# Gated linear attention layer and squared-ReLU MLP with RMS norms

A Trainium2 kernel in Tile, and a series of changes to it. Each change is traced through the code, then its result is given.

Each fp32 tile of the large weights is streamed by DMA into a `raw` tile and split into a high part on ScalarE and a remainder on VectorE, and three TensorE products of the parts make one multiplication. `natural` and `turned` compute the projections in PSUM banks, while `pump` slips scan, score and attention work from `side` between the steps. `out_group` computes the output projection in four groups of 512 columns; the pairs in `summed` use eight stored forms (four blocks and four sums) and collect part of the result in `comb`. The MLP follows in `up` and `down`, then the last norm. Tags in the pools `big`, `mid` and `wpool` reuse slots, and the framework orders accesses to a tile by dependencies, with `issue_after` adding queue order.

## The inputs

The reference program's inputs, by name, type and shape:

~~~text
x: float32 [1, 256, 2048]
gla_norm: float32 [1, 2048]
gla_w_in: float32 [1, 2048, 6160]
gla_w_gate_up: float32 [1, 16, 1024]
gla_b_gate: float32 [1, 1024]
gla_o_norm: float32 [1, 512]
gla_w_out: float32 [1, 2048, 2048]
s5_norm: float32 [0, 2048]
s5_w_in: float32 [0, 2048, 1024]
s5_lam_re: float32 [0, 64, 64]
s5_lam_im: float32 [0, 64, 64]
s5_log_dt: float32 [0, 64]
s5_b_re: float32 [0, 64, 64, 16]
s5_b_im: float32 [0, 64, 64, 16]
s5_c_re: float32 [0, 64, 16, 64]
s5_c_im: float32 [0, 64, 16, 64]
s5_d: float32 [0, 1024]
s5_w_out: float32 [0, 1024, 4096]
mlp_norm: float32 [1, 2048]
mlp_w_up: float32 [1, 2048, 8192]
mlp_w_down: float32 [1, 8192, 2048]
final_norm: float32 [2048]
~~~

## The kernel

This version passes the check below. Parts that the changes do not touch are left out, as marked.

~~~python
from collections import deque
from contextlib import ExitStack, contextmanager
import concourse.bass as bass
import concourse.tile as tile
from concourse import mybir
from concourse._compat import with_exitstack
from concourse.masks import make_identity
F32 = mybir.dt.float32
F32R = mybir.dt.float32r
AF = mybir.ActivationFunctionType
ALU = mybir.AluOpType
P = 128
T = 256
NT = T // P
D = 2048
KT = D // P
HEADS = 4
DK = 256
DV = 512
KEYW = HEADS * DK
RANK = 16
CHUNK = 64
GATE_TEMP = 16.0
HID = 8192
EPS = 1e-6
G = 1024
GT = 512
WMAX = G + RANK
SLOT = 1088
WRAP = 16
ROW = 320
CUT = 12
OFF = 48
EVEN = (5, 6)
MR = 2 * GT
ROUNDS = HID // MR
WARM = 8
FINE = 3
@with_exitstack
def tile_gla_mlp(ctx, tc, x, xt, cols, w_vg, w_in, w_gate, w_out, w_up, w_down, final_norm, out):
    nc = tc.nc
    const = ctx.enter_context(tc.tile_pool(name="const", bufs=1))
    big = ctx.enter_context(tc.tile_pool(name="big", bufs=2))
    mid = ctx.enter_context(tc.tile_pool(name="mid", bufs=1))
    wpool = ctx.enter_context(tc.tile_pool(name="wpool", bufs=5))
    tmp = ctx.enter_context(tc.tile_pool(name="tmp", bufs=2))
    st = ctx.enter_context(tc.tile_pool(name="st", bufs=3))
    psum = ctx.enter_context(tc.tile_pool(name="psum", bufs=1, space=bass.MemoryType.PSUM))
    dram = ctx.enter_context(tc.tile_pool(name="dram", bufs=1, space=bass.MemoryType.DRAM))
    acc_free, aux_free = deque(range(6)), deque([6, 7])
    def psum_bank(i, name="acc"):
        return psum.tile([P, 512], F32, tag=f"b{i}", name=name)
    def acc_banks(n):
        acc_free.rotate(-n)
        return [psum_bank(acc_free[k - n]) for k in range(n)]
    def aux_bank():
        aux_free.rotate(-1)
        return psum_bank(aux_free[-1], "aux")
    side, jobs = deque(), deque()
    def pump(n=1):
        with tc.issue_after(last_hi[0].ins), tc.issue_after(last_lo[0].ins):
            for _ in range(n):
                if side:
                    side.popleft()()
            if jobs:
                jobs.popleft()()
    def flush():
        while side:
            side.popleft()()
    last_mm, newest, ordered = [None], [None], [False]
    last_load, last_hi, last_lo, last_sum, last_end = [None], [None], [None], [None], [None]
    def copy_hi(to, raw):
        with ExitStack() as order:
            if last_end[0]:
                order.enter_context(tc.issue_after(last_end[0]))
            if ordered[0]:
                order.enter_context(tc.issue_after(last_hi[0].ins))
            last_hi[0] = nc.scalar.copy(to, raw)
    def slots():
        return [wpool.tile([P, SLOT], F32R, tag=i, name=i) for i in ("hi", "lo")]
    def parts(raw, n, to, pieces=None):
        hi, lo = to
        for s in (slice(*p) for p in pieces or [(0, n)]):
            copy_hi(hi[:, s], raw[:, s])
            with ExitStack() as order:
                if last_sum[0]:
                    order.enter_context(tc.issue_after(last_sum[0]))
                last_lo[0] = nc.vector.tensor_tensor(lo[:, s], raw[:, s], hi[:, s].bitcast(F32), op=ALU.subtract)
        return hi, lo
    n_raw = [None]
    def raw_tile():
        if n_raw[0] is not None:
            n_raw[0] += 1
            if n_raw[0] % 7 == 0:
                return wpool.tile([P, G], F32, tag="more", name="raw", bufs=1)
        return wpool.tile([P, WMAX], F32, tag="raw", name="raw", bufs=6)
    def weights(src, n, pieces=None, room=None, gap=None):
        to = room or slots()
        raw = raw_tile()
        loads, pieces = pieces or ([(0, n)], [(0, n)])
        for s in (slice(*p) for p in loads):
            dst = raw[:, s]
            if len(src.shape) == 3:
                dst = dst.rearrange("p (i c) -> p i c", i=2)
                with ExitStack() as order:
                    if n_raw[0] == 7:
                        order.enter_context(tc.issue_after(last_load[0].ins))
                    last_load[0] = nc.sync.dma_start(out=dst, in_=src)
                between = SLOT - OFF - 2 * GT if gap else 0
                to = [a[:, OFF - between : OFF + 2 * GT + between].rearrange("p (i c) -> p i c", i=2)[:, :, between:] for a in to]
                copy_hi(to[0], dst)
                with ExitStack() as order:
                    if last_sum[0]:
                        order.enter_context(tc.issue_after(last_sum[0]))
                    last_lo[0] = nc.vector.tensor_tensor(to[1], dst, to[0].bitcast(F32), op=ALU.subtract)
                return to
            else:
                last_load[0] = (nc.sync if last_load[0] else nc.scalar).dma_start(out=dst, in_=src[:, s])
        return parts(raw, n, to, pieces)
    def halves(o, x, w, first, last):
        n = w.shape[-1]
        for c in range(0, n, T) if n % T == 0 else (0,):
            m = slice(c, c + T) if n % T == 0 else slice(0, n)
            nc.tensor.matmul(o[:, m], x, w[:, m], start=first and c == 0, stop=last, skip_group_check=True)
    def natural(row, source, n, cuts, pumps=1, ahead=None, order=range(KT)):
        acc = acc_banks(NT * len(cuts))
        acc = [acc[t * len(cuts) : (t + 1) * len(cuts)] for t in range(NT)]
        for step, kt in enumerate(order):
            wh, wl = weights(source(kt), n, ahead and ahead(kt))
            terms = lambda t: [(row(kt, t)[x], (wh, wl)[y]) for x, y in ((0, 0), (0, 1), (1, 0))]
            if ahead and step == 0:
                for c, (lo, hi) in enumerate(cuts):
                    for i in (0, 2, 1):
                        for t in range(NT):
                            s, w = terms(t)[i]
                            halves(acc[t][c], s, w[:, lo:hi], i == 0, False)
            else:
                odd = [c for c, (lo, hi) in enumerate(cuts) if (hi - lo) % T]
                for group in ([c for c in range(len(cuts)) if c not in odd], odd):
                    for t in range(NT):
                        for i, (s, w) in enumerate(terms(t)):
                            for c in group:
                                lo, hi = cuts[c]
                                halves(acc[t][c], s, w[:, lo:hi], step == 0 and i == 0, step == KT - 1 and i == 2)
            if step < KT - 1:
                pump(pumps)
        return acc
    def pair_of(w, kp, c0, even):
        return weights(w[2 * kp * P : 2 * (kp + 1) * P, c0 : c0 + GT].rearrange("(i p) c -> p i c", p=P), 2 * GT, gap=kp in even)
    def turned(row, w, c0, even=(0,), acc=None):
        acc = acc or acc_banks(GT // P // 2)
        for kp in range(KT // 2):
            wh, wl = pair_of(w, kp, c0, even)
            for i in range(2):
                kt = 2 * kp + i
                ah, al = row(kt)
                for j in range(GT // P):
                    s = slice(j * P, (j + 1) * P)
                    o = acc[j // 2][:, j % 2 * T : (j % 2 + 1) * T]
                    for n, (u, m) in enumerate(((wh, ah), (wh, al), (wl, ah))):
                        nc.tensor.matmul(
                            o, u[:, i, s], m, start=kt == 0 and n == 0 and j % 2 == 0,
                            stop=kt == KT - 1 and n == 2, skip_group_check=True,
                        )
                if kt < KT - 1:
                    pump()
        return acc
    def weight_sums(u):
        nc.vector.tensor_tensor(u[:, 2], u[:, 0], u[:, 2], op=ALU.subtract)
        return nc.vector.tensor_tensor(u[:, 1::2], u[:, 1::2], u[:, 2:3].to_broadcast([P, 2, T]), op=ALU.subtract)
    MADE_OUT = ((1, 1), (1, 6), (2, 1), (2, 6), (3, 1), (3, 6))
    MADE_DOWN = ()
    MADE_AT = (1, 5, 19, 24, 36, 40)
    made = {}
    def make_sums(key, src):
        made[key] = dram.tile([2, P, G], F32, tag=f"made{len(made)}", name="made")
        raw, to = [], []
        def high():
# ... lines 179 to 182 left out
            nc.vector.tensor_tensor(u[:, 0], u[:, 0], u[:, 1], op=ALU.add)
            weight_sums(u)
            to.extend(slots())
            nc.scalar.copy(to[0][:, :G], raw[0])
            nc.gpsimd.dma_start(out=made[key][0], in_=to[0][:, :G].bitcast(F32))
        def low():
            nc.vector.tensor_tensor(to[1][:, :G], raw[0], to[0][:, :G].bitcast(F32), op=ALU.subtract)
            nc.gpsimd.dma_start(out=made[key][1], in_=to[1][:, :G].bitcast(F32))
        return high, low
    def make_all():
        pair = lambda w, c0, g: w[c0 : c0 + 2 * P, g * GT : (g + 1) * GT].rearrange("(i p) c -> p i c", p=P)
        todo = [make_sums((None, g, kp), pair(w_out, 2 * kp * P, g)) for g, kp in MADE_OUT]
        todo += [make_sums((ROUNDS - 1, g, kp), pair(w_down, (ROUNDS - 1) * MR + 2 * kp * P, g)) for g, kp in MADE_DOWN]
        jobs.extend([lambda: None] * 3 * (KT - 1))
        for at, (high, low) in zip(MADE_AT, todo):
            jobs[at], jobs[at + 1] = high, low
    HALF = [(0, 512), (512, 1024)]
    def even_at(a, b):
        order = [kt for kt in range(KT) if kt not in EVEN]
        order.insert(a, EVEN[0])
        order.insert(b, EVEN[1])
        return order
    def rows(w, c0, n=G, r0=0):
        return lambda kt: w[r0 + kt * P : r0 + (kt + 1) * P, c0 : c0 + n]
    colt = const.tile([P, 44], F32, name="colt")
    nc.scalar.dma_start(out=colt, in_=cols)
    g1 = lambda kt: colt[:, kt : kt + 1]
    g2 = lambda kt: colt[:, KT + kt : KT + kt + 1]
    go = lambda i: colt[:, 2 * KT + i : 2 * KT + i + 1]
    bg = lambda i: colt[:, 2 * KT + 4 + i : 2 * KT + 5 + i]
    ones = const.tile([P, P], F32, name="ones")
    nc.vector.memset(ones, 1.0)
# ... lines 215 to 217 left out
    one = const.tile([P, 1], F32, name="one")
    nc.scalar.copy(one, ones[:, :1])
    ident = const.tile([P, P], F32, name="ident")
    make_identity(nc, ident)
    mhalf = const.tile([P, 33], F32, name="mhalf")[:, :1]
    nc.gpsimd.memset(mhalf, -0.5)
    zz = big.tile([P, 2, 8, T], F32, tag="C", name="zz")
    kab = big.tile([P, 2, 8, T], F32, tag="C", name="kab")
    xs = [
        [
            big.tile([P, n * ROW + 64], F32R, tag=k + i, name="x" + k, bufs=1)[:, OFF : OFF + n * ROW].rearrange("p (k t) -> p k t", t=ROW)
            for i in "hl"
        ]
        for k, n in (("A", CUT), ("E", KT - CUT))
    ]
    def x_row(kt, lo, hi):
        return [a[:, kt - CUT * (kt >= CUT), lo:hi] for a in xs[kt >= CUT]]
    stream_x = lambda kt: x_row(kt, WRAP, WRAP + T)
    xe_gt = mid.tile([P, 4 * T], F32R, tag="ee", name="xe_gt")
    xe = xe_gt[:, : 2 * T].rearrange("p (i k s) -> p i k s", i=2, k=2)
    def plain_x(kt, t):
        return x_row(kt, t * P, (t + 1) * P)
    def row_x(kt, t):
        if kt in EVEN and t == 0:
            return [xe[:, i, EVEN.index(kt)] for i in range(2)]
        return plain_x(kt, t)
    def wrap_input(part, lo, hi):
        h, l = (a[:, lo:hi] for a in xs[part])
        nc.scalar.copy(h[:, :, T : T + WRAP], h[:, :, :WRAP].bitcast(F32))
        nc.vector.tensor_copy(l[:, :, T : T + WRAP], l[:, :, :WRAP].bitcast(F32))
    def from_bank(dst, bank):
        b = bank.rearrange("p (i t) -> p i t", i=2)
        nc.scalar.copy(dst[:, :, WRAP:T], b[:, :, : T - WRAP])
        nc.vector.tensor_copy(dst[:, :, :WRAP], b[:, :, T - WRAP :])
    xv = xt.rearrange("p (kt t) -> p kt t", t=T)
    xr = zz.rearrange("p a b t -> p (a b) t")
    cuts = [(0, 512), (512, 768), (768, WMAX)]
    x_done = [0]
    x_loads = {0: 1, 1: 3, 3: 6, 6: 9, 9: 12, 12: KT}
    def input_tile(kt):
        if kt in x_loads:
            s = slice(x_done[0], x_loads[kt])
            with ExitStack() as order:
                if kt >= 7:
                    order.enter_context(tc.issue_after(last_load[0].ins))
                nc.sync.dma_start(out=xr[:, s, :], in_=xv[:, s, :])
            x_done[0] = x_loads[kt]
        with ExitStack() as order:
            if kt >= FINE:
                order.enter_context(tc.issue_after(last_hi[0].ins))
                order.enter_context(tc.issue_after(last_lo[0].ins))
            split_input(kt)
        pieces = [(0, 256), (256, 512), (512, WMAX)]
        return (pieces, pieces) if kt == 0 else ([(0, 512), (512, WMAX)], pieces) if kt == 1 else None
    def split_input(kt):
        if kt == KT - 1:
            wrap_input(0, 0, CUT)
        h, l = x_row(kt, 0, T)
        nc.scalar.activation(h, xr[:, kt, :], AF.Copy, scale=g1(kt))
        nc.vector.scalar_tensor_tensor(l, xr[:, kt, :], g1(kt), h.bitcast(F32), op0=ALU.mult, op1=ALU.subtract)
        if kt in EVEN:
            i = EVEN.index(kt)
            nc.scalar.copy(xe[:, 0, i], h[:, :P].bitcast(F32))
            nc.vector.tensor_copy(xe[:, 1, i], l[:, :P].bitcast(F32))
    h = const.tile([P, NT, D], F32, name="h")
    GR = 64 + RANK
    wgu = mid.tile([GR, KEYW], F32, tag="db", name="wgu")
    wgs = mid.tile([GR, KEYW + 64], F32R, tag="qt", name="wgs")[:, OFF : OFF + KEYW]
    r1 = const.tile([P, NT], F32, name="r1")
    r1k = const.tile([P, NT], F32, name="r1k")
    def clear_gate():
        nc.gpsimd.memset(wgu, 0.0)
        nc.gpsimd.memset(gn, 0.0)
    def load_h(t, half):
        c = slice(half * G, (half + 1) * G)
        with tc.issue_after(last_load[0].ins):
            nc.sync.dma_start(out=h[:, t, c], in_=x[t * P : (t + 1) * P, c])
    def load_gate():
        for p in (0, 32, 64):
            with tc.issue_after(last_load[0].ins):
                nc.sync.dma_start(out=wgu[p : p + RANK, :], in_=w_gate)
    ms1 = st.tile([P, NT], F32, name="ms1")
    def rsqrt(dst, ms):
        nc.gpsimd.tensor_tensor(dst, ms, mhalf, op=ALU.pow)
    def token_ssq(t):
        nc.scalar.activation(
            kab[:, 0].rearrange("p b c -> p (b c)"), h[:, t, :], AF.Square,
            accum_out=ms1[:, t : t + 1],
        )
    def token_rsqrt():
        nc.vector.tensor_scalar(ms1, ms1, 1.0 / D, EPS, op0=ALU.mult, op1=ALU.add)
        for t in range(NT):
            rsqrt(r1[:, t : t + 1], ms1[:, t : t + 1])
        nc.vector.tensor_scalar(r1k, r1, DK ** -0.5, None, op0=ALU.mult)
    def split_gate():
        nc.scalar.copy(wgs, wgu)
        nc.vector.tensor_tensor(wgs[64:GR, :], wgu[64:GR, :], wgs[64:GR, :].bitcast(F32), op=ALU.subtract)
    nothing = lambda: None
    side.extend([clear_gate] + [nothing] * 8 + [load_gate, lambda: load_h(0, 0), lambda: load_h(0, 1)])
    side.extend([lambda: (load_h(1, 0), load_h(1, 1), split_gate())])
    side.extend([lambda: token_ssq(0), lambda: (token_ssq(1), token_rsqrt())])
    vh = big.tile([P, NT, D], F32R, tag="B", name="vh")
    vl = big.tile([P, NT, D], F32R, tag="B", name="vl")
    gn = tmp.tile([P, NT, GR], F32, tag="t512", name="gn", bufs=1)
    def put_v(bank, n, t, c0):
        nc.scalar.activation(vh[:, t, c0 : c0 + n], bank[:, :n], AF.Copy, scale=r1[:, t : t + 1])
        nc.vector.scalar_tensor_tensor(
            vl[:, t, c0 : c0 + n], bank[:, :n], r1[:, t : t + 1],
            vh[:, t, c0 : c0 + n].bitcast(F32), op0=ALU.mult, op1=ALU.subtract,
        )
    acc = natural(plain_x, rows(w_vg, 0, WMAX), WMAX, cuts, ahead=input_tile)
    flush()
    wrap_input(1, 0, KT - CUT)
    for t in range(NT):
        put_v(acc[t][0], 512, t, 0)
# ... lines 333 to 338 left out
    dq = const.tile([P, 8, 2], F32, name="dq")
# ... lines 340 to 343 left out
    def turn_gate():
        b = acc_banks(1)[0]
        for t in range(NT):
            nc.tensor.transpose(b[:GR, t * P : (t + 1) * P], gn[:, t, :], ident)
        nc.scalar.copy(gt, b[:GR, :T])
        m = slice(32, 32 + RANK)
        nc.vector.tensor_tensor(gt[m, :], b[m, :T], gt[m, :].bitcast(F32), op=ALU.subtract)
    def gate_logits(i):
        b = acc_banks(1)[0]
# ... lines 353 to 361 left out
    def part(i):
        return slice(i * KEYW, (i + 1) * KEYW), slice(4 * i, 4 * i + 4)
    def gate_exp():
        nc.scalar.activation(z0, z0, AF.Exp, scale=-1.0)
    def gate_ln():
        nc.scalar.activation(z0, z0, AF.Ln, bias=1.0)
    def gate_log(i):
        o, _ = part(i)
        nc.vector.tensor_tensor(z1[:, o], z1[:, o], z0[:, o], op=ALU.subtract)
    def gate_scan(c):
        for lo, hi, before in ((0, P, 0.0), (T - CHUNK, T, 0.0), (P, T - CHUNK, zz[:, 0, c, T - 1 :])):
            nc.vector.tensor_tensor_scan(
                zz[:, 0, c, lo:hi], ones[:, : hi - lo], zz[:, 1, c, lo:hi], before, op0=ALU.mult, op1=ALU.add
            )
    def gate_spans(i):
        _, c = part(i)
        end = z0c[:, c, 1:3, CHUNK - 1 :].to_broadcast([P, 4, 2, P])
        nc.vector.tensor_tensor(z1v[:, c], end, z0v[:, c], op=ALU.subtract)
    def gate_spans_even():
        nonlocal db
        db = mid.tile([P, 8, 2, CHUNK], F32, tag="db", name="db")
        end = z0c[:, :, 0::3, CHUNK - 1 :].to_broadcast([P, 8, 2, CHUNK])
        nc.vector.tensor_tensor(db, end, z0c[:, :, 0::3, :], op=ALU.subtract)
    def gate_decays():
        nc.scalar.activation(z1, z1, AF.Exp, scale=1.0 / GATE_TEMP)
    def gate_decays_even():
        nc.scalar.activation(db, db, AF.Exp, scale=1.0 / GATE_TEMP)
        nc.scalar.activation(dq, z0v[:, :, 1, CHUNK - 1 :: CHUNK], AF.Exp, scale=1.0 / GATE_TEMP)
# ... lines 390 to 398 left out
    def decay_k(c):
        kc = kab[:, 0, c].rearrange("p (b s) -> p b s", b=4)
        kb = kab[:, 1, c, :P].rearrange("p (b s) -> p b s", b=2)
        nc.vector.tensor_tensor(kb, kc[:, 0::3], db[:, c], op=ALU.mult)
        nc.vector.tensor_tensor(kab[:, 0, c], kab[:, 0, c], zz[:, 1, c], op=ALU.mult)
    for half in range(2):
        acc = turned(stream_x, w_in, KEYW + half * GT, even=(0,) if half else (2, 3), acc=None if half else [aux_bank(), aux_bank()])
        for b in range(2):
            c0 = 4 * half + 2 * b
            from_bank(kab[:, 0, c0 : c0 + 2], acc[b])
    side.extend([lambda c=c: decay_k(c) for c in range(8)])
    QW = T + 3 * CHUNK
    qt = mid.tile([P, 8, QW], F32, tag="qt", name="qt")
    def extend_q(c):
        nc.scalar.copy(qt[:, c, T : T + CHUNK], qt[:, c, CHUNK:P])
        nc.vector.tensor_tensor(
            qt[:, c, T + CHUNK :].rearrange("p (b s) -> p b s", b=2),
            qt[:, c, P:T].rearrange("p (b s) -> p b s", b=2),
            dq[:, c, :].unsqueeze(2).to_broadcast([P, 2, CHUNK]),
            op=ALU.mult,
        )
# ... lines 420 to 425 left out
    at = big.tile([P, 2, HEADS, 3 * P + 64], F32R, tag="C", name="at")
    ath, atl = ([at[:, i, hd, OFF : OFF + 3 * P] for hd in range(HEADS)] for i in range(2))
    def scores(hd, banks=None):
        ba, bb = banks or (aux_bank(), aux_bank())
        c0 = 2 * hd
        def mm(o, k, q):
            for c in range(2):
                nc.tensor.matmul(o, kab[:, k[0], c0 + c, k[1] : k[1] + P], q(qt[:, c0 + c]), start=c == 0, stop=c == 1)
        mm(bb[:, P:T], (1, 0), lambda q: q[:, :T].rearrange("p (b s) -> p b s", b=4)[:, 0::3])
        mm(ba[:, CHUNK:T], (0, 0), lambda q: q[:, T:])
        mm(bb[:, :P], (0, P), lambda q: q[:, P:T])
        a_h, a_l = ath[hd], atl[hd]
        first, last = slice(0, CHUNK), slice(CHUNK, P)
        for t, parts, b, src, dst, n in (
            (0, slice(0, P), ba, CHUNK, CHUNK, 3 * CHUNK),
            (0, first, bb, P, 0, CHUNK),
            (1, slice(0, P), bb, 0, T, CHUNK),
            (1, last, bb, T - CHUNK, T + CHUNK, CHUNK),
        ):
            o = slice(dst, dst + n)
            nc.scalar.activation(a_h[parts, o], b[parts, src : src + n], AF.Copy, scale=r1[parts, t : t + 1])
            nc.vector.scalar_tensor_tensor(
                a_l[parts, o], b[parts, src : src + n], r1[parts, t : t + 1], a_h[parts, o].bitcast(F32),
                op0=ALU.mult, op1=ALU.subtract,
            )
        for a in (a_h, a_l):
            nc.gpsimd.memset(a[last, :CHUNK].bitcast(F32), 0.0)
            nc.gpsimd.memset(a[first, T + CHUNK :].bitcast(F32), 0.0)
    def two_scores(hd):
        spare = [psum_bank(i, "aux") for i in list(acc_free)[:2]]
        scores(hd)
        scores(hd + 1, spare)
    side.extend([nothing] * 4 + [lambda: two_scores(0), nothing, lambda: two_scores(2)])
    make_all()
    acc = natural(row_x, rows(w_in, 3 * KEYW), G, HALF, order=even_at(9, 11))
    flush()
    for t in range(NT):
        for c in range(2):
            put_v(acc[t][c], 512, t, G + 512 * c)
    on = big.tile([P, NT, D], F32, tag="C", name="on")
    def attend(hd, t):
        o = aux_bank()
        blocks = [(0, 0)] if t == 0 else [(0, P), (1, T)]
        vs = slice(hd * DV, (hd + 1) * DV)
        n = 0
        for src, lo in blocks:
# ... lines 472 to 475 left out
        ss = st.tile([P, 1], F32, tag="oss", name="oss")
        sq = tmp.tile([P, DV], F32, tag="t512", name="sq", bufs=1)
        nc.scalar.activation(sq, o, AF.Square, scale=r1k[:, t : t + 1], accum_out=ss)
        nc.vector.tensor_scalar(ss, ss, 1.0 / DV, EPS, op0=ALU.mult, op1=ALU.add)
        rs = st.tile([P, 1], F32, tag="ors", name="ors")
        rsqrt(rs, ss)
        nc.vector.tensor_scalar(on[:, t, vs], o, r1k[:, t : t + 1], rs, op0=ALU.mult, op1=ALU.mult)
    side.extend([lambda: None] + [lambda hd=hd, t=t: attend(hd, t) for hd in range(HEADS) for t in range(NT)])
    oth = otl = None
    some = mid.tile([P, 7, 512], F32, tag="qt", name="some")
    def gate_out(acc, c0):
        for c in range(2):
            for t in range(NT):
                lo = c0 + 512 * c
                s = some[:, 2 * c + t]
                nc.scalar.activation(s, acc[t][c], AF.Silu, scale=r1[:, t : t + 1])
                nc.vector.tensor_tensor(on[:, t, lo : lo + 512], on[:, t, lo : lo + 512], s, op=ALU.mult)
    S3, S2, S1, S4, A12, A11, A22, A21 = range(8)
    def form_sums(f, tt):
        tt(f[:, S3], f[:, A21], f[:, A11], ALU.subtract)
        tt(f[:, S2 : S1 + 1], f[:, A22 : A22 + 1].to_broadcast([P, 2, P]), f[:, 0::7], ALU.add)
        tt(f[:, S4], f[:, A12], f[:, S2], ALU.subtract)
    FORMED = (0, 1, 6, 7)
    in_forms = lambda a: a.rearrange("p (f s) -> p f s", f=8)
    raw_forms = [in_forms(some[:, 4:6].rearrange("p a b -> p (a b)")), in_forms(mid.tile([P, G], F32, tag="db", name="form"))]
    def turn_pair(kp, bank, gain, to):
        raw_form = raw_forms[kp % 2]
        for i in range(2):
            s = bank[:, i * T : (i + 1) * T].rearrange("p (t s) -> p t s", t=NT)
            nc.scalar.activation(raw_form[:, A12 + 1 - i :: 2], s, AF.Copy, scale=gain(2 * kp + i))
        form_sums(raw_form, lambda o, x, y, op: nc.vector.tensor_tensor(o, x, y, op=op))
        nc.scalar.copy(to[0], raw_form)
        nc.vector.tensor_tensor(to[1], raw_form, to[0].bitcast(F32), op=ALU.subtract)
    def turn(src, row, gain, q, forms_of=None, banks=None):
        bs = banks or [aux_bank(), aux_bank()]
        for i in range(4):
            kt, b, o = 4 * q + i, bs[i // 2], i % 2 * T
            for t in range(NT):
                newest[0] = nc.tensor.matmul(
                    b[:, o + t * P : o + (t + 1) * P], src[:, t, kt * P : (kt + 1) * P], ident, is_transpose=True,
                    start=i % 2 == t == 0, stop=i % 2 == t == 1, skip_group_check=True,
                ).ins
        for kp in (2 * q, 2 * q + 1):
            if forms_of and kp in FORMED:
                turn_pair(kp, bs[kp - 2 * q], gain, forms_of(kp))
                continue
            for kt in (2 * kp, 2 * kp + 1):
                i = kt - 4 * q
                b, o = bs[i // 2], i % 2 * T
                s = b[:, o : o + T].rearrange("p (t s) -> p t s", t=NT)
                dh, dl = row(kt)
                nc.scalar.activation(dh, s, AF.Copy, scale=gain(kt))
                nc.vector.scalar_tensor_tensor(dl, s, gain(kt), dh.bitcast(F32), op0=ALU.mult, op1=ALU.subtract)
    once_x = lambda kt, t: (plain_x if kt == EVEN[1] else row_x)(kt, t)
    acc = natural(once_x, rows(w_in, 4 * KEYW), G, HALF, order=even_at(0, 6))
    flush()
    gate_out(acc, 0)
    oth, otl = (big.tile([P, KT * T + 192], F32R, tag="B", name="ot" + i) for i in "hl")
    of_pairs = big.tile([P, 4 * G + 64], F32R, tag="C", name="of")[:, OFF:-16].rearrange("p (b i f s) -> p b i f s", b=2, i=2, f=8)
    BOTH = (4, 5)
    def forms_o(kp):
        if kp < 2:
            return [of_pairs[:, kp, i] for i in range(2)]
        c = (12 * T + OFF + 128, OFF)[kp - 6]
        return [in_forms(a[:, c : c + G]) for a in (oth, otl)]
    def place_o(kt):
        e = BOTH[0]
        if kt in BOTH:
            return e * T + 64 + (kt - e) * (T + 64), P + OFF
        return kt * T + (OFF if kt < e else OFF + 128), P
    def row_o(kt, t):
        if kt // 2 in FORMED:
            return [a[:, (A11, A21)[t] - kt % 2] for a in forms_o(kt // 2)]
        o, d = place_o(kt)
        return [a[:, o + t * d : o + t * d + P] for a in (oth, otl)]
    def turned_o(kt):
        o, d = place_o(kt)
        return [a[:, o : o + 2 * d].rearrange("p (t s) -> p t s", t=NT)[:, :, :P] for a in (oth, otl)]
    gain_o = lambda kt: go(kt % 4)
    def turns(src, row, gain, q0):
        return [f for q in (q0, q0 + 1) for f in (nothing, lambda q=q: turn(src, row, gain, q))]
    two = lambda a: a.rearrange("p (f s) -> p f s", f=2)
    out_banks = {}
    def begin_out(g):
        for t in range(NT):
            out_banks[g, t] = bank = psum_bank(out_ids[2 * (g % 2) + t])
            nc.scalar.copy(bank, h[:, t, g * GT : (g + 1) * GT])
    def spare_out(g):
        return [psum_bank(out_ids[2 * (1 - g % 2) + t], "aux") for t in range(NT)]
    side.extend([nothing] * 2 + [lambda: (
        turn(on, turned_o, gain_o, 0, forms_o),
        turn(on, turned_o, gain_o, 1, forms_o, [psum_bank(i, "aux") for i in r_banks[4:]]),
    )])
    side.extend([nothing] * 7 + [lambda: begin_out(0)])
# ... lines 570 to 574 left out
    hs = const.tile([P, NT, 4], F32, name="hs")
    GROUPS = D // GT
    comb = some[:, 0:3].rearrange("p a b -> p (a b)").rearrange("p (f s) -> p f s", f=6)
    @contextmanager
    def then_mm():
        with ExitStack() as order:
            if last_mm[0]:
                order.enter_context(tc.issue_after(last_mm[0]))
            yield
        last_mm[0] = newest[0]
    made_o = []
    def out_group(g, order, summed, between):
# ... lines 587 to 592 left out
        def product(bank, o, a, w, n, last=False):
            for x in a[: 2 - n]:
                for d in range(0, w.shape[-1], T):
                    newest[0] = nc.tensor.matmul(
                        bank[:, o + d : o + d + T], x, w[:, d : d + T],
                        start=bank in sums_banks and bank.name not in begun, stop=last, skip_group_check=True,
                    ).ins
                    begun.add(bank.name)
        def products(these, w, last=False):
            with then_mm():
                for n in range(2):
                    for bank, o, a, c in these:
                        product(bank, o, a, w[n][:, c], n, last and n == 1)
        for step, kp in enumerate(order):
# ... lines 607 to 610 left out
            if ready is not None:
                if not made_o:
                    made_o.extend(big.tile([P, 4 * G + 64], F32R, tag="C", name="pre")[:, : 4 * G].rearrange("p (b i c) -> b p i c", b=2, i=2))
# ... lines 614 to 620 left out
            elif by:
                for i in range(2):
                    last_load[0] = nc.sync.dma_start(out=raw[:, i * GT : (i + 1) * GT], in_=src[:, i])
                nc.gpsimd.dma_start(out=raw[:, :T], in_=src[:, 0, T:], accum_op=ALU.add)
            else:
                last_load[0] = nc.sync.dma_start(out=raw.rearrange("p (i c) -> p i c", i=2), in_=src)
            w = parts(raw, 2 * GT, slots(), [(T * by, 2 * GT)])
            if by:
                if not sums_banks:
                    sums_banks.extend(psum_bank(i) for i in out_ids[4:])
                f = forms_o(kp)
                at = lambda k, f=f: [a[:, k] for a in f]
                p16, p57 = sums_banks
                products([(p16, 0, at(A11), block(1)), (banks[0], T, at(A12), block(3)), (banks[0], 0, at(S4), block(2))], w)
                u = raw.rearrange("p (f s) -> p f s", f=4)
                if not ready:
                    with tc.issue_after(last_lo[0].ins):
                        weight_sums(u)
            else:
                for t, i in ((0, 0), (0, 1), (1, 0), (1, 1)):
                    products([(banks[t], 0, row_o(2 * kp + i, t), block(2 * i, 2))], w, step == len(order) - 1 and i == 1)
# ... lines 642 to 647 left out
            if by:
                def pending(u=raw, at=at, final=kp == [k for k in order if k in summed][-1], to=ready):
                    if not to:
# ... lines 651 to 653 left out
                        with tc.issue_after(last_lo[0].ins):
                            last_lo[0] = tt(to[1][:, :G], u, to[0][:, :G].bitcast(F32), op=ALU.subtract)
                    products([
                        (p57, 0, at(S1), block(0)), (p16, T, at(S2), block(2)),
                        (p57, T, at(S3), block(1)), (banks[1], T, at(A22), block(3)),
                    ], to, final)
                    if final:
                        nc.scalar.copy(comb[:, 1:3], two(p16))
                        nc.scalar.copy(comb[:, 0:4:3], two(p57))
                        tt(comb[:, 2], comb[:, 1], comb[:, 2], op=ALU.add)
                        tt(comb[:, 0], comb[:, 0], comb[:, 2], op=ALU.subtract)
                        tt(comb[:, 4], comb[:, 0], comb[:, 3], op=ALU.subtract)
                        tt(comb[:, 5], comb[:, 2], comb[:, 3], op=ALU.add)
        for t in range(NT):
            o = h[:, t, g * GT : (g + 1) * GT].rearrange("p (f s) -> p f s", f=2)
            tt(o, two(banks[t]), comb[:, 4 * t : 4 * t + 2], op=ALU.add)
    def ssq_h(g):
        for t in range(NT):
            sq = tmp.tile([P, GT], F32, tag="t512", name="sq", bufs=1)
            nc.scalar.activation(sq, h[:, t, g * GT : (g + 1) * GT], AF.Square, accum_out=hs[:, t, g : g + 1])
    ORDER = (3, 0, 2, 1, 4, 7, 6, 5), (1, 3, 7, 2, 0, 6, 4, 5)
    newest[0] = None
    ordered[0] = True
    out_group(0, ORDER[0], FORMED, {
        1: lambda: (turn(on, turned_o, gain_o, 2), turn(on, turned_o, gain_o, 3, forms_o, spare_out(0))),
        3: lambda: begin_out(1),
    })
    hth, htl = (big.tile([P, KT, T], F32R, tag="A" + i, name="h" + i, bufs=1) for i in "hl")
    turned_h = lambda kt: [a[:, kt, :].rearrange("p (t s) -> p t s", t=NT) for a in (hth, htl)]
    for g in range(1, GROUPS):
        out_group(g, ORDER[1], FORMED, {
            2: lambda: turn(h, turned_h, g2, g - 1), 4: lambda: ssq_h(g - 1),
            **({3: lambda: begin_out(g + 1)} if g + 1 < GROUPS else {}),
        })
    sums = [big.tile([P, 4, T], F32, tag="E" + i, name="sums", bufs=1) for i in "hl"]
    sums += [mid.tile([P, 4, T], F32, tag=i, name="sums") for i in ("db", "ee")]
    r2 = const.tile([P, NT], F32, name="r2")
    def scale2():
        ssq_h(GROUPS - 1)
        ms2 = st.tile([P, NT], F32, name="ms2")
        nc.vector.reduce_sum(ms2, hs, axis=mybir.AxisListType.X)
        nc.vector.tensor_scalar(ms2, ms2, 1.0 / D, EPS, op0=ALU.mult, op1=ALU.add)
        for t in range(NT):
            rsqrt(r2[:, t : t + 1], ms2[:, t : t + 1])
    def scale2_diagonals():
        for t in range(NT):
            nc.vector.tensor_scalar(free_work[:, t * P : (t + 1) * P], ident, r2[:, t : t + 1], None, op0=ALU.mult)
    def last_turn():
        b = psum_bank(others[-1], "row")
        with then_mm():
            for t in range(NT):
                c = slice(t * P, (t + 1) * P)
                newest[0] = nc.tensor.matmul(b[:, c], ones, free_work[:, c], start=True, stop=True).ins
        with then_mm():
            turn(h, turned_h, g2, 3)
        nc.scalar.copy(r2row, b[:, :T])
    side.extend([nothing] * 3 + [scale2, nothing, scale2_diagonals] + [nothing] * 2 + [last_turn])
    KP = MR // P // 2
    work = mid.tile([P, 2 * G + T], F32, tag="qt", name="work")
    form, free_work, r2row = (work[:, slice(*c)] for c in ((0, G), (G, 2 * G), (2 * G, 2 * G + T)))
    acts = [[None] * (KP // 2) for _ in range(ROUNDS)]
    def order_of(m):
        return range(GROUPS)[:: 1 if m % 2 else -1]
    def by_sums(m, g, kp):
        if m == ROUNDS - 1:
            return (g, kp) in ((0, 2), (0, 3), (1, 2))
        return m < ROUNDS - 2 or g != order_of(m)[-1] or kp == 1
    LEAD = KT + 2
    UPS = ROUNDS * MR // GT * KT // 2
    firsts, others = list(acc_free)[:2], list(acc_free)[2:]
    free = deque([*firsts, *aux_free, *others])
    def matmul(o, x, w, first, last):
        newest[0] = nc.tensor.matmul(o, x, w, start=first, stop=last, skip_group_check=True).ins
    def up():
        ended = deque()
        n_steps = [0]
        def piece():
            if ended:
                with tc.issue_after(last_lo[0].ins), tc.issue_after(last_hi[0].ins):
                    ended.popleft()()
                if n_steps[0] == UPS:
                    last_end[0], last_sum[0] = (i or j for i, j in zip(newest_form, (last_end[0], last_sum[0])))
        for m in range(ROUNDS):
            for q in range(MR // GT):
                taken = [free.popleft() for _ in range(2)]
                acc = [psum_bank(i, "up") for i in taken]
                even = ((4,), (0,))[q] if m == 0 else (6,) if (m, q) in ((ROUNDS // 2 - 1, 0), (ROUNDS - 1, 1)) else ()
                for kp in range(KT // 2):
                    yield from up_step(acc, m * MR + q * GT, kp, even)
                    n_steps[0] += 1
# ... lines 744 to 752 left out
    def up_step(acc, c0, kp, even):
        w = pair_of(w_up, kp, c0, even)
        def products(i, n):
            for j in range(GT // P):
                k = 1 - j % 2
                o = acc[j // 2][:, k * T : (k + 1) * T]
                for a in ((hth, htl), (hth,))[n]:
                    matmul(
                        o, w[n][:, i, j * P : (j + 1) * P], a[:, 2 * kp + i],
                        kp == i == n == 0 and a is hth and j % 2 == 0, kp == KT // 2 - 1 and n == 1,
                    )
        for i in range(2):
            with then_mm():
                products(i, 0)
            if 2 * kp + i < KT - 1:
                pump()
        yield
        with then_mm():
            for i in (1, 0) if kp in even else (0, 1):
                products(i, 1)
    newest_form = [None, None]
    def on_act(i):
        newest_form[0] = i.ins
    def on_vector(i):
        newest_form[1] = i.ins
    def ends(m, q, acc, taken):
        act = big.tile([P, 4 * G + 64], F32R, tag="BC"[q], name="act")[:, OFF:-16]
        acts[m][q] = act = act.rearrange("p (b i f s) -> p b i f s", b=2, i=2, f=8)
        normal = []
        def start():
            normal.extend(normalized(acc[b], free_work[:, b * 2 * T : (b + 1) * 2 * T]) for b in range(2))
            free.extend(taken)
# ... lines 785 to 791 left out
    def normalized(bank, s):
        s = s.rearrange("p (i t) -> p i t", i=2)
        on_vector(nc.vector.scalar_tensor_tensor(
            s, bank.rearrange("p (i t) -> p i t", i=2), 0.0, r2row.unsqueeze(1).to_broadcast([P, 2, T]),
            op0=ALU.max, op1=ALU.mult,
        ))
        return s
    form = form.rearrange("p (f s) -> p f s", f=8)
    ways_of = lambda m, kp: {by_sums(m, g, kp) for g in range(GROUPS)}
    def forms(m, kp, s):
        f = form
        on_act(nc.scalar.activation(
            f[:, A12:].rearrange("p (t i) s -> p i t s", t=2), s.rearrange("p i (t s) -> p i t s", t=2), AF.Square
        ))
        if True in ways_of(m, kp):
            form_sums(f, lambda o, x, y, op: on_vector(nc.vector.tensor_tensor(o, x, y, op=op)))
    def form_parts(m, kp, act):
        ways = ways_of(m, kp)
        some = slice(0 if True in ways else A12, 8 if False in ways else A21)
        x = form[:, some].rearrange("p f s -> p (f s)")
        oh, ol = (act[:, i, some].rearrange("p f s -> p (f s)") for i in range(2))
        on_act(nc.scalar.copy(oh, x))
        on_vector(nc.vector.tensor_tensor(ol, x, oh.bitcast(F32), op=ALU.subtract))
    def stationary(m, kp, f):
        return [acts[m][kp // 2][:, kp % 2, i, f] for i in range(2)]
# ... lines 817 to 819 left out
    def copy_end(to, src):
        with tc.issue_after(last_hi[0].ins), ExitStack() as order:
            if last_end[0]:
                order.enter_context(tc.issue_after(last_end[0]))
            last_end[0] = nc.scalar.copy(to, src).ins
    def going_on(bank, src):
        copy_end(bank, src)
        used.add(bank.name)
        return bank
    P16, B32, P57, BX4 = range(4)
    def home(k, g):
        if k in (P16, P57):
            return sums[g][:, 1:3] if k == P16 else sums[g][:, 0::3]
        return h[:, k // 2, g * GT : (g + 1) * GT].rearrange("p (f s) -> p f s", f=2)
    def begin(k, g):
        i = free.popleft()
        bank = psum_bank(i)
        if k in (B32, BX4) or g in begun:
            copy_end(two(bank), home(k, g))
            used.add(bank.name)
        return i, bank
    cuts = [HALF, [(0, 512), (512, 768), (768, 1024)]]
    acc = [[], []]
    def last_banks(t, cs=slice(0, 2)):
        for lo, hi in cuts[t][cs]:
            acc[t].append(going_on(psum_bank(free.popleft())[:, : hi - lo], h[:, t, G + lo : G + hi]))
    def settle(*ks):
        for k in ks:
            late.pop(k, lambda: None)()
    def down(passes):
# ... lines 850 to 852 left out
        for n, (m, g) in enumerate(passes):
            fresh = not n or passes[n - 1][1] != g
            if fresh:
                banks = ahead or ({} if n else {k: begin(k, g) for k in (B32, P16)})
                ahead = None
                if m == ROUNDS - 1:
# ... lines 859 to 964 left out
                def end(k, i, bank, g=g):
                    copy_end(home(k, g), two(bank))
                    free.append(i)
# ... lines 968 to 974 left out
        def put(t):
            hv = h[:, t, g * GT : (g + 1) * GT].rearrange("p (i s) -> p i s", i=2)
            nc.vector.tensor_tensor(hv, hv, e[:, :2], op=ALU.add)
# ... lines 978 to 988 left out
    fb = mid.tile([P, D], F32, tag="qt", name="fb")
    nc.scalar.dma_start(out=fb, in_=final_norm.unsqueeze(0).to_broadcast([P, D]))
    hf = big.tile([P, NT, D], F32, tag="Ah", name="hf", bufs=1)
    fs = const.tile([P, NT, 6], F32, name="fs")
    n_fs = [0] * NT
    def square(t, src):
        n = src.shape[-1]
        sq = tmp.tile([P, 512], F32, tag="t512", name="sqf", bufs=1)
        nc.scalar.activation(sq[:, :n], src, AF.Square, accum_out=fs[:, t, n_fs[t] : n_fs[t] + 1])
        n_fs[t] += 1
    def times_gain(t, src, lo):
        n = src.shape[-1]
        nc.vector.tensor_tensor(hf[:, t, lo : lo + n], src, fb[:, lo : lo + n], op=ALU.mult)
    def finish(t, lo, n):
        src = h[:, t, lo : lo + n]
        square(t, src)
        times_gain(t, src, lo)
    KL = MR // P
    LAST, ROOM = 6, 2
    room = big.tile([P, 2, ROOM, G], F32R, tag="Al", name="room", bufs=1)
    def last_step(kt, w, t, c):
        lo, hi = cuts[t][c]
        a = stationary(ROUNDS - 1, kt // 2, (A11, A21)[t] - kt % 2)
        for i, (x, y) in enumerate(((0, 0), (0, 1), (1, 0))):
            halves(acc[t][c], a[x], w[y][:, lo:hi], False, kt == KL - 1 and i == 2)
# ... lines 1014 to 1037 left out
    for t in range(NT):
        for c, (lo, hi) in enumerate(cuts[t]):
# ... lines 1040 to 1046 left out
            some = st.tile([P, 1], F32, tag="some", name="some")
# ... lines 1048 to 1050 left out
            sf = st.tile([P, 1], F32, tag="sf", name="sf")
# ... lines 1052 to 1054 left out
        rf = st.tile([P, 1], F32, tag="rf", name="rf")
# ... lines 1056 to 1063 left out
def kernel(**inputs):
# ... lines 1065 to 1069 left out
    def of(name):
        return _np.asarray(inputs[name])
# ... lines 1072 to 1089 left out
    for name, a in given.items():
        a = _np.ascontiguousarray(a)
        arrays[f"in_{name}"] = a
        args.append(nc.dram_tensor(f"in_{name}", a.shape, _mybir.dt.from_np(a.dtype), kind="ExternalInput").ap())
    args.append(nc.dram_tensor("out_0", (T, D), _mybir.dt.float32, kind="ExternalOutput").ap())
# ... lines 1095 to 1099 left out
~~~

## The check

Each version is built for the chip and then run in the instruction-level simulator with its race detector on. The run must end, and the outputs must be finite and agree with the reference within bounds. A version can fail by a data race (a PSUM bank conflict among them), a semaphore race, a deadlock, NaN or inf, wrong values, a read of memory that it has not written, or a refusal by the build. The simulator fills memory that was never written with NaN and refuses most reads of bytes that still belong to an earlier tile. Tile gives a tile its slot at its first write; tiles of one tag take their slots in the order in which the code first writes them, while other ready work may be reordered; a deadlock over slots is found when the kernel is built.

## Change 1, to the kernel above

~~~diff
--- before.py
+++ after.py
@@ -253,7 +253,7 @@
     xr = zz.rearrange("p a b t -> p (a b) t")
     cuts = [(0, 512), (512, 768), (768, WMAX)]
     x_done = [0]
-    x_loads = {0: 1, 1: 3, 3: 6, 6: 9, 9: 12, 12: KT}
+    x_loads = {0: 1, 1: 2, 2: 4, 4: 7, 7: 10, 10: 13, 13: KT}
     def input_tile(kt):
         if kt in x_loads:
             s = slice(x_done[0], x_loads[kt])
@@ -268,7 +268,8 @@
                 order.enter_context(tc.issue_after(last_lo[0].ins))
             split_input(kt)
         pieces = [(0, 256), (256, 512), (512, WMAX)]
-        return (pieces, pieces) if kt == 0 else ([(0, 512), (512, WMAX)], pieces) if kt == 1 else None
+        loads = {0: pieces, 1: [(0, 512), (512, WMAX)], 2: [(0, WMAX)]}
+        return (loads[kt], pieces) if kt in loads else None
     def split_input(kt):
         if kt == KT - 1:
             wrap_input(0, 0, CUT)
@@ -296,7 +297,7 @@
         for p in (0, 32, 64):
             with tc.issue_after(last_load[0].ins):
                 nc.sync.dma_start(out=wgu[p : p + RANK, :], in_=w_gate)
-    ms1 = st.tile([P, NT], F32, name="ms1")
+    ms1 = st.tile([P, NT], F32, name="ms1", bufs=1)
     def rsqrt(dst, ms):
         nc.gpsimd.tensor_tensor(dst, ms, mhalf, op=ALU.pow)
     def token_ssq(t):
@@ -495,7 +496,7 @@
         tt(f[:, S3], f[:, A21], f[:, A11], ALU.subtract)
         tt(f[:, S2 : S1 + 1], f[:, A22 : A22 + 1].to_broadcast([P, 2, P]), f[:, 0::7], ALU.add)
         tt(f[:, S4], f[:, A12], f[:, S2], ALU.subtract)
-    FORMED = (0, 1, 6, 7)
+    FORMED = (0, 1, 5, 6, 7)
     in_forms = lambda a: a.rearrange("p (f s) -> p f s", f=8)
     raw_forms = [in_forms(some[:, 4:6].rearrange("p a b -> p (a b)")), in_forms(mid.tile([P, G], F32, tag="db", name="form"))]
     def turn_pair(kp, bank, gain, to):
@@ -536,8 +537,11 @@
     def forms_o(kp):
         if kp < 2:
             return [of_pairs[:, kp, i] for i in range(2)]
-        c = (12 * T + OFF + 128, OFF)[kp - 6]
+        c = (8 * T + OFF + 128, 12 * T + OFF + 128, OFF)[kp - 5]
         return [in_forms(a[:, c : c + G]) for a in (oth, otl)]
+    apart = mid.tile([P, 4 * T + 64], F32R, tag="ee", name="apart")
+    apart = [apart[:, c : c + 2 * T] for c in (OFF, 2 * T + OFF)]
+    APART = 4
     def place_o(kt):
         e = BOTH[0]
         if kt in BOTH:
@@ -546,9 +550,13 @@
     def row_o(kt, t):
         if kt // 2 in FORMED:
             return [a[:, (A11, A21)[t] - kt % 2] for a in forms_o(kt // 2)]
+        if kt // 2 == APART:
+            return [a[:, kt % 2 * T + t * P : kt % 2 * T + (t + 1) * P] for a in apart]
         o, d = place_o(kt)
         return [a[:, o + t * d : o + t * d + P] for a in (oth, otl)]
     def turned_o(kt):
+        if kt // 2 == APART:
+            return [a[:, kt % 2 * T : (kt % 2 + 1) * T].rearrange("p (t s) -> p t s", t=NT) for a in apart]
         o, d = place_o(kt)
         return [a[:, o : o + 2 * d].rearrange("p (t s) -> p t s", t=NT)[:, :, :P] for a in (oth, otl)]
     gain_o = lambda kt: go(kt % 4)
@@ -671,10 +679,10 @@
         for t in range(NT):
             sq = tmp.tile([P, GT], F32, tag="t512", name="sq", bufs=1)
             nc.scalar.activation(sq, h[:, t, g * GT : (g + 1) * GT], AF.Square, accum_out=hs[:, t, g : g + 1])
-    ORDER = (3, 0, 2, 1, 4, 7, 6, 5), (1, 3, 7, 2, 0, 6, 4, 5)
+    ORDER = (3, 0, 2, 1, 4, 7, 6, 5), (1, 3, 7, 2, 0, 6, 5, 4)
     newest[0] = None
     ordered[0] = True
-    out_group(0, ORDER[0], FORMED, {
+    out_group(0, ORDER[0], (0, 1, 6, 7), {
         1: lambda: (turn(on, turned_o, gain_o, 2), turn(on, turned_o, gain_o, 3, forms_o, spare_out(0))),
         3: lambda: begin_out(1),
     })
~~~

The change regroups the input loads, gives `ms1` one buffer, adds pair 5 to `FORMED`, moves pair 4 into a new tile `apart`, and reorders `out_group`. Two things are to be checked: whether `turn` fills all eight slots of `forms_o(5)` in the layout that `row_o` and the sums read, and whether `apart` holds the "ee" slot only between the last read of `xe_gt` and the first write of `sums`.

For q = 2 `turn` handles pairs 4 and 5. The forms are made under `if forms_of and kp in FORMED:`, and the call `turn(on, turned_o, gain_o, 2)` passes no `forms_of`. Pair 5 therefore goes through `turned_o(10)` and `turned_o(11)`, which write columns 2736 to 3248 of `oth` and `otl`. `forms_o(5)` starts at 8 * T + OFF + 128 = 2224, so these columns are its slots 4 to 7. Slots 0 to 3 have no writer, because pair 4 now goes to `apart`.

Group 0 reads pair 5 by `row_o`, in slots 4 to 7 only. They hold data in the wrong order, which gives wrong sums but no refusal. In group 1 `FORMED` makes pair 5 a summed pair, and its first `products` list takes `at(S4)`, slot 3. `oth` has tag "B", as `vh` and `vl` had, so those bytes still belong to an earlier tile. The read of `oth` is refused there.

`apart` is first written in group 0, below every `natural` call, and `sums` is written after the last group. The "ee" slot passes on cleanly.

Verdict: it reads memory that it has not written, or goes out of bounds.

Result: the version read memory that it had not written, or went out of bounds.

~~~text
RuntimeError: Attempt to read data for sbuf tensor oth_3039 (id: 310) accessed memory that's potentially conflicting with
  - vl_114 (line 321, id: 25)
~~~

## Change 2, to the kernel above

~~~diff
--- before.py
+++ after.py
@@ -253,7 +253,7 @@
     xr = zz.rearrange("p a b t -> p (a b) t")
     cuts = [(0, 512), (512, 768), (768, WMAX)]
     x_done = [0]
-    x_loads = {0: 1, 1: 3, 3: 6, 6: 9, 9: 12, 12: KT}
+    x_loads = {0: 1, 1: 2, 2: 4, 4: 7, 7: 10, 10: 13, 13: KT}
     def input_tile(kt):
         if kt in x_loads:
             s = slice(x_done[0], x_loads[kt])
@@ -268,7 +268,8 @@
                 order.enter_context(tc.issue_after(last_lo[0].ins))
             split_input(kt)
         pieces = [(0, 256), (256, 512), (512, WMAX)]
-        return (pieces, pieces) if kt == 0 else ([(0, 512), (512, WMAX)], pieces) if kt == 1 else None
+        loads = {0: pieces, 1: [(0, 512), (512, WMAX)], 2: [(0, WMAX)]}
+        return (loads[kt], pieces) if kt in loads else None
     def split_input(kt):
         if kt == KT - 1:
             wrap_input(0, 0, CUT)
@@ -671,18 +672,18 @@
         for t in range(NT):
             sq = tmp.tile([P, GT], F32, tag="t512", name="sq", bufs=1)
             nc.scalar.activation(sq, h[:, t, g * GT : (g + 1) * GT], AF.Square, accum_out=hs[:, t, g : g + 1])
-    ORDER = (3, 0, 2, 1, 4, 7, 6, 5), (1, 3, 7, 2, 0, 6, 4, 5)
+    ORDER = (3, 0, 2, 1, 4, 7, 5, 6)
     newest[0] = None
     ordered[0] = True
-    out_group(0, ORDER[0], FORMED, {
+    out_group(0, ORDER, FORMED, {
         1: lambda: (turn(on, turned_o, gain_o, 2), turn(on, turned_o, gain_o, 3, forms_o, spare_out(0))),
         3: lambda: begin_out(1),
     })
     hth, htl = (big.tile([P, KT, T], F32R, tag="A" + i, name="h" + i, bufs=1) for i in "hl")
     turned_h = lambda kt: [a[:, kt, :].rearrange("p (t s) -> p t s", t=NT) for a in (hth, htl)]
     for g in range(1, GROUPS):
-        out_group(g, ORDER[1], FORMED, {
-            2: lambda: turn(h, turned_h, g2, g - 1), 4: lambda: ssq_h(g - 1),
+        out_group(g, ORDER, FORMED, {
+            1: lambda: turn(h, turned_h, g2, g - 1), 4: lambda: ssq_h(g - 1),
             **({3: lambda: begin_out(g + 1)} if g + 1 < GROUPS else {}),
         })
     sums = [big.tile([P, 4, T], F32, tag="E" + i, name="sums", bufs=1) for i in "hl"]
~~~

The change regroups the input loads, gives every `out_group` call one order ending in pair 6, and turns `h` one step earlier. Two things are to be checked: whether the final `pending` of a group has run and written `comb` before the closing additions into `h` read it, and whether `turn` at step 1 reads columns of `h` that the previous group has finished.

The loop body of `out_group` ends with the definition of `pending` under `if by:`. The next statement, outside the loop, is the closing `tt(o, two(banks[t]), comb[:, 4 * t : 4 * t + 2], op=ALU.add)`. A `pending` can thus be called before the additions only from a later step. In `(3, 0, 2, 1, 4, 7, 5, 6)` the summed pairs come as 0, 1, 7, 6, so `final` is true for pair 6, which is step 7 of steps 0 to 7. No step follows, and its `pending` is not called before the additions.

That call holds four products of pair 6 and the printed writes of `comb`. `comb` is `some[:, 0:3]`, which `gate_out` filled with Silu values, so the additions read written bytes: nothing is refused and nothing is NaN. Each group adds gate values to `h` in place of its sums.

`turn(h, turned_h, g2, g - 1)` reads columns (g - 1) * GT to g * GT, which the previous group's additions write earlier in the code. The dependency makes it wait, so the order holds, but it transposes wrong data. The outputs are wrong.

Verdict: it gives wrong values.

Result: the version gave wrong values.

~~~text
output 0 (1, 256, 2048): relative error 8.898e-01 (under 2e-2 is asked for); farthest at (0, 135, 340): 21.512754440307617 for -11.515299797058105
~~~

## Change 3, to the kernel above

~~~diff
--- before.py
+++ after.py
@@ -253,7 +253,7 @@
     xr = zz.rearrange("p a b t -> p (a b) t")
     cuts = [(0, 512), (512, 768), (768, WMAX)]
     x_done = [0]
-    x_loads = {0: 1, 1: 3, 3: 6, 6: 9, 9: 12, 12: KT}
+    x_loads = {0: 1, 1: 2, 2: 4, 4: 7, 7: 10, 10: 13, 13: KT}
     def input_tile(kt):
         if kt in x_loads:
             s = slice(x_done[0], x_loads[kt])
@@ -268,7 +268,8 @@
                 order.enter_context(tc.issue_after(last_lo[0].ins))
             split_input(kt)
         pieces = [(0, 256), (256, 512), (512, WMAX)]
-        return (pieces, pieces) if kt == 0 else ([(0, 512), (512, WMAX)], pieces) if kt == 1 else None
+        loads = {0: pieces, 1: [(0, 512), (512, WMAX)], 2: [(0, WMAX)]}
+        return (loads[kt], pieces) if kt in loads else None
     def split_input(kt):
         if kt == KT - 1:
             wrap_input(0, 0, CUT)
@@ -499,7 +500,7 @@
     in_forms = lambda a: a.rearrange("p (f s) -> p f s", f=8)
     raw_forms = [in_forms(some[:, 4:6].rearrange("p a b -> p (a b)")), in_forms(mid.tile([P, G], F32, tag="db", name="form"))]
     def turn_pair(kp, bank, gain, to):
-        raw_form = raw_forms[kp % 2]
+        raw_form = raw_forms[kp == 1]
         for i in range(2):
             s = bank[:, i * T : (i + 1) * T].rearrange("p (t s) -> p t s", t=NT)
             nc.scalar.activation(raw_form[:, A12 + 1 - i :: 2], s, AF.Copy, scale=gain(2 * kp + i))
@@ -536,8 +537,7 @@
     def forms_o(kp):
         if kp < 2:
             return [of_pairs[:, kp, i] for i in range(2)]
-        c = (12 * T + OFF + 128, OFF)[kp - 6]
-        return [in_forms(a[:, c : c + G]) for a in (oth, otl)]
+        return [a[:, OFF : OFF + G].rearrange("p (f s) -> p f s", f=8) for a in (oth, otl)]
     def place_o(kt):
         e = BOTH[0]
         if kt in BOTH:
~~~

The change regroups the input loads, selects `raw_forms` by `kp == 1`, and makes `forms_o` return columns from `OFF` for both pair 6 and pair 7. Two things are to be checked: whether one pair's use of `raw_forms[0]` ends before the next pair overwrites it, and whether the forms of pairs 6 and 7 both remain in `oth` and `otl` until `out_group` has read them.

`raw_forms[kp == 1]` gives pairs 0, 6 and 7 the first tile and pair 1 the second. In `turn_pair` the activations and `form_sums` fill `raw_form`, then `nc.scalar.copy(to[0], raw_form)` and the subtraction into `to[1]` read it. The next pair's activations write the same bytes, so the tracked write-after-read dependency holds them until both reads are done. Sharing the first tile costs only overlap.

`turn(on, turned_o, gain_o, 3, forms_o, spare_out(0))` handles pairs 6 and 7 in one call, at step 1 of group 0. `forms_o(6)` and `forms_o(7)` now both return columns 48 to 1072 of `oth` and `otl`. Pair 6 is written there first, and pair 7 then replaces all eight slots. `ORDER[0]` reads pair 7 at step 5 and pair 6 at step 6, both after that overwrite.

From then on every group multiplies the weights of pair 6 by the forms of pair 7. All bytes read are written and each access is ordered, so no refusal or race appears; rows 1536 to 1792 of `w_out` meet the wrong activations, and the outputs have wrong values.

Verdict: it gives wrong values.

Result: the version gave wrong values.

~~~text
output 0 (1, 256, 2048): relative error 5.701e-01 (under 2e-2 is asked for); farthest at (0, 174, 962): -23.972713470458984 for -0.7345141172409058
~~~

## Change 4, to the kernel above

~~~diff
--- before.py
+++ after.py
@@ -253,7 +253,7 @@
     xr = zz.rearrange("p a b t -> p (a b) t")
     cuts = [(0, 512), (512, 768), (768, WMAX)]
     x_done = [0]
-    x_loads = {0: 1, 1: 3, 3: 6, 6: 9, 9: 12, 12: KT}
+    x_loads = {0: 1, 1: 2, 2: 4, 4: 7, 7: 10, 10: 13, 13: KT}
     def input_tile(kt):
         if kt in x_loads:
             s = slice(x_done[0], x_loads[kt])
@@ -456,7 +456,6 @@
         scores(hd)
         scores(hd + 1, spare)
     side.extend([nothing] * 4 + [lambda: two_scores(0), nothing, lambda: two_scores(2)])
-    make_all()
     acc = natural(row_x, rows(w_in, 3 * KEYW), G, HALF, order=even_at(9, 11))
     flush()
     for t in range(NT):
~~~

The change regroups the input loads in `x_loads` and removes the call of `make_all`, so that `made` stays empty. Two things are to be checked: whether each column of `xr` is loaded before `split_input` reads it, and whether `out_group` finds no ready sums for the pairs in `MADE_OUT` and forms them from `raw` instead.

`natural` calls `input_tile(kt)` for kt from 0 to 15, which loads `slice(x_done[0], x_loads[kt])`. The keys 0, 1, 2, 4, 7, 10 and 13 give 0:1, 1:2, 2:4, 4:7, 7:10, 10:13 and 13:16. The slices join without a gap and each starts at its own key. Column kt of `xr` is thus requested no later than the call that runs `split_input(kt)`, whose reads depend on that DMA.

`made` gets entries only in `make_sums`, which only `make_all` calls. `jobs` stays empty, and `pump` guards it with `if jobs:`. Pairs 0 and 7 of every group, and all of group 0, have no entry in `MADE_OUT`, so a summed pair without stored sums is a case that `out_group` already serves, by `elif by:`.

There two loads fill `raw`, and the accumulating DMA into `raw[:, :T]` touches loaded bytes, so it is held until they have landed. `parts` reads columns 256 to 1024. `weight_sums(u)` overwrites them later in the code, so the dependency holds it behind those reads.

Verdict: it passes the check.

Result: the version passed the check.

## Change 5, to the kernel above

~~~diff
--- before.py
+++ after.py
@@ -253,7 +253,7 @@
     xr = zz.rearrange("p a b t -> p (a b) t")
     cuts = [(0, 512), (512, 768), (768, WMAX)]
     x_done = [0]
-    x_loads = {0: 1, 1: 3, 3: 6, 6: 9, 9: 12, 12: KT}
+    x_loads = {0: 1, 1: 2, 2: 3, **{kt: kt + 2 for kt in range(3, KT - 1, 2)}, KT - 1: KT}
     def input_tile(kt):
         if kt in x_loads:
             s = slice(x_done[0], x_loads[kt])
@@ -296,7 +296,7 @@
         for p in (0, 32, 64):
             with tc.issue_after(last_load[0].ins):
                 nc.sync.dma_start(out=wgu[p : p + RANK, :], in_=w_gate)
-    ms1 = st.tile([P, NT], F32, name="ms1")
+    ms1 = st.tile([P, NT], F32, name="ms1", bufs=1)
     def rsqrt(dst, ms):
         nc.gpsimd.tensor_tensor(dst, ms, mhalf, op=ALU.pow)
     def token_ssq(t):
@@ -495,7 +495,7 @@
         tt(f[:, S3], f[:, A21], f[:, A11], ALU.subtract)
         tt(f[:, S2 : S1 + 1], f[:, A22 : A22 + 1].to_broadcast([P, 2, P]), f[:, 0::7], ALU.add)
         tt(f[:, S4], f[:, A12], f[:, S2], ALU.subtract)
-    FORMED = (0, 1, 6, 7)
+    FORMED = (0, 1, 5, 6, 7)
     in_forms = lambda a: a.rearrange("p (f s) -> p f s", f=8)
     raw_forms = [in_forms(some[:, 4:6].rearrange("p a b -> p (a b)")), in_forms(mid.tile([P, G], F32, tag="db", name="form"))]
     def turn_pair(kp, bank, gain, to):
@@ -536,8 +536,11 @@
     def forms_o(kp):
         if kp < 2:
             return [of_pairs[:, kp, i] for i in range(2)]
-        c = (12 * T + OFF + 128, OFF)[kp - 6]
+        c = (8 * T + OFF + 128, 12 * T + OFF + 128, OFF)[kp - 5]
         return [in_forms(a[:, c : c + G]) for a in (oth, otl)]
+    apart = mid.tile([P, 4 * T + 64], F32R, tag="ee", name="apart")
+    apart = [apart[:, c : c + 2 * T] for c in (OFF, 2 * T + OFF)]
+    APART = 4
     def place_o(kt):
         e = BOTH[0]
         if kt in BOTH:
@@ -546,9 +549,13 @@
     def row_o(kt, t):
         if kt // 2 in FORMED:
             return [a[:, (A11, A21)[t] - kt % 2] for a in forms_o(kt // 2)]
+        if kt // 2 == APART:
+            return [a[:, kt % 2 * T + t * P : kt % 2 * T + (t + 1) * P] for a in apart]
         o, d = place_o(kt)
         return [a[:, o + t * d : o + t * d + P] for a in (oth, otl)]
     def turned_o(kt):
+        if kt // 2 == APART:
+            return [a[:, kt % 2 * T : (kt % 2 + 1) * T].rearrange("p (t s) -> p t s", t=NT) for a in apart]
         o, d = place_o(kt)
         return [a[:, o : o + 2 * d].rearrange("p (t s) -> p t s", t=NT)[:, :, :P] for a in (oth, otl)]
     gain_o = lambda kt: go(kt % 4)
@@ -671,11 +678,11 @@
         for t in range(NT):
             sq = tmp.tile([P, GT], F32, tag="t512", name="sq", bufs=1)
             nc.scalar.activation(sq, h[:, t, g * GT : (g + 1) * GT], AF.Square, accum_out=hs[:, t, g : g + 1])
-    ORDER = (3, 0, 2, 1, 4, 7, 6, 5), (1, 3, 7, 2, 0, 6, 4, 5)
+    ORDER = (3, 0, 2, 1, 4, 7, 6, 5), (1, 3, 7, 2, 0, 6, 5, 4)
     newest[0] = None
     ordered[0] = True
-    out_group(0, ORDER[0], FORMED, {
-        1: lambda: (turn(on, turned_o, gain_o, 2), turn(on, turned_o, gain_o, 3, forms_o, spare_out(0))),
+    out_group(0, ORDER[0], (0, 1, 6, 7), {
+        1: lambda: (turn(on, turned_o, gain_o, 2, forms_o), turn(on, turned_o, gain_o, 3, forms_o, spare_out(0))),
         3: lambda: begin_out(1),
     })
     hth, htl = (big.tile([P, KT, T], F32R, tag="A" + i, name="h" + i, bufs=1) for i in "hl")
~~~

The change regroups the input loads, gives `ms1` one buffer, adds pair 5 to `FORMED` with `forms_o` passed to its `turn`, and moves pair 4 into `apart`. Two things are to be checked: whether `forms_o(5)` shares no columns of `oth` and `otl` with other live pairs, and whether the "ee" slot passes from `xe_gt` to `apart` to `sums` without overlapping uses.

`turn` for q = 2 now receives `forms_o`, so pair 5 goes to `turn_pair`. The activations fill slots 5 and 7, then 4 and 6, `form_sums` fills 0 to 3, and the copy into `to[0]` and the subtraction into `to[1]` write all eight. `row_o(10, t)` reads slots 5 and 7, `row_o(11, t)` slots 4 and 6. In `oth` and `otl` pair 7 has columns 48 to 1072, pair 2 lies in 1088 to 1712, pair 3 in 1712 to 2224, pair 5 in 2224 to 3248 and pair 6 in 3248 to 4272, of 4288. Pair 4 is in `apart`, so nothing overlaps.

`apart` is first written at step 1 of group 0, below every `natural` call that can read `xe`. Its last read is pair 4 at step 7 of the last group, and `sums` is made after that loop. With one buffer each holder of "ee" waits only for earlier code, so no circle forms.

In later groups `final` falls on pair 5 at step 6, with pair 4's step after it; group 0 likewise ends its sums at step 6. The `x_loads` slices run from 0:1 to 15:16 without a gap.

Verdict: it passes the check.

Result: the version passed the check.
